# A change to a kernel

A Trainium2 kernel in Tile for eight cores. Each change is traced through the code before it is run; then its result is given, and at the end why.

## The inputs

From the reference program:

~~~python
D_MODEL = 1024
BATCH = 1
SEQ = 1024
DEPTH = 1
CTX_LEN = 256
GRID_W = 64
D_MIX = D_MODEL
RET_HEADS = 4
RET_DK = 64
RET_DV = 128
D_RET_QK = RET_HEADS * RET_DK
D_RET_V = RET_HEADS * RET_DV
FOURIER_GROUPS = 4
FOURIER_CH = 128
D_FOURIER = FOURIER_GROUPS * FOURIER_CH
D_IN = 2 * D_RET_QK + 3 * D_RET_V + D_FOURIER
D_FF = 2816
RET_CHUNK = 128
ROPE_BASE = 10000.0
N_MOD = 9
EPS = 1e-6
kernel_name = "hybrid_retention_fourier_macaron_dit_block"
_drawn_inputs = setup_float32
def setup_float32(seed: int = 0) -> dict:
    key = jax.random.key(0)
    ks = jax.random.split(key, 18)
    f32 = jnp.float32
    nrm = lambda k, shape, s: (jax.random.normal(k, shape, f32) * s)
    gain = lambda k, shape: 1.0 + 0.02 * jax.random.normal(k, shape, f32)
    base_decay = jnp.log(1.0 - 2.0 ** (-5.0 - jnp.arange(RET_HEADS, dtype=f32)))
    ret_log_decay = base_decay[None, None, :] * (1.0 + 0.05 * jax.random.normal(ks[11], (DEPTH, 2, RET_HEADS), f32))
    return {
        "x": nrm(ks[0], (BATCH, SEQ, D_MODEL), 1.0),
        "c": nrm(ks[1], (BATCH, D_MODEL), 1.0),
        "ctx": nrm(ks[2], (BATCH, CTX_LEN, D_MODEL), 1.0),
        "c_ctx": nrm(ks[3], (D_MODEL,), 1.0),
        "w_mod": nrm(ks[4], (DEPTH, D_MODEL, N_MOD * D_MODEL), 0.5 * D_MODEL ** -0.5),
        "b_mod": nrm(ks[5], (DEPTH, N_MOD * D_MODEL), 0.02),
        "norm_ffn1": gain(ks[6], (DEPTH, D_MODEL)),
        "w13_ffn1": nrm(ks[7], (DEPTH, D_MODEL, 2 * D_FF), D_MODEL ** -0.5),
        "w2_ffn1": nrm(ks[8], (DEPTH, D_FF, D_MODEL), D_FF ** -0.5),
        "norm_mix": gain(ks[9], (DEPTH, D_MODEL)),
        "w_in": nrm(ks[10], (DEPTH, D_MODEL, D_IN), D_MODEL ** -0.5),
        "ret_log_decay": ret_log_decay,
        "w_out": nrm(ks[12], (DEPTH, D_MIX, D_MODEL), D_MIX ** -0.5),
        "norm_ffn2": gain(ks[13], (DEPTH, D_MODEL)),
        "w13_ffn2": nrm(ks[14], (DEPTH, D_MODEL, 2 * D_FF), D_MODEL ** -0.5),
        "w2_ffn2": nrm(ks[15], (DEPTH, D_FF, D_MODEL), D_FF ** -0.5),
        "norm_final": gain(ks[16], (D_MODEL,)),
    }
def setup_float32(seed=0):
    import zlib
    import numpy as np
    out = dict(_drawn_inputs(seed))
    spreads = {}
    factors = {'norm_ffn1': 8.0, 'norm_mix': 32.967, 'norm_ffn2': 22.326, 'norm_final': 8.366}
    for name, (base, spread) in spreads.items():
        noise = np.random.default_rng([zlib.crc32(name.encode()), seed]).standard_normal(out[name].shape)
        drawn = base * np.exp(spread * noise) if base else spread * noise
        out[name] = __import__('jax').numpy.asarray(drawn.astype(out[name].dtype))
    for name, factor in factors.items():
        out[name] = (out[name] * factor).astype(out[name].dtype)
    return out
def setup_inputs():
    return {k: jnp.asarray(v).astype(jnp.bfloat16) for k, v in setup_float32(0).items()}
~~~

## The kernel

This version passes the check below. Parts that the changes do not touch are left out, as marked.

~~~python
from contextlib import ExitStack
import numpy as np
from concourse import mybir, bass
from concourse.libnrt import logical_to_physical_core_id, get_dma_mask_from_physical, PhysicalAddress
ALL = [list(range(8))]
BF = mybir.dt.bfloat16
F32 = mybir.dt.float32
ACT = mybir.ActivationFunctionType
OP = mybir.AluOpType
EPS = 1e-6
NJ = 11
def input_shard_spec():
    return {}
def _np_bf16(a):
    import ml_dtypes
    return np.asarray(a, dtype=np.float32).astype(ml_dtypes.bfloat16)
KC_D, KC_L, KC_XI, KC_Z, KC_ZC, KC_F0, KC_F1 = 0, 128, 256, 384, 385, 393, 394
KC_P0, KC_P1, KC_Q0, KC_Q1, KC_OH, KC_ROPE, KC_N = 395, 396, 397, 398, 399, 407, 407 + 192
def _core_consts():
    out = np.zeros((8, 128, KC_N), np.float32)
    m = np.arange(128)[:, None]
    c = np.arange(128)[None, :]
    inv = 10000.0 ** (-np.arange(16, dtype=np.float32) / 16)
    for r in range(8):
        p = r % 2
        d = (c - m) if p == 0 else (m - c)
        out[r, :, KC_D:KC_D + 128] = np.maximum(d, 0)
        out[r, :, KC_L:KC_L + 128] = 0.125 * (d >= 0)
        out[r, :, KC_XI:KC_XI + 128] = (c + 1) if p == 0 else (128 - c)
        out[r, :, KC_Z] = (127 - np.arange(128)) if p == 0 else np.arange(128)
        mm = 32 * np.arange(8)[None, :] + np.arange(32)[:, None]
        out[r, 0:32, KC_ZC:KC_ZC + 8] = (255 - mm) if p == 0 else mm
        f0, f1 = float(p == 0), float(p == 1)
        out[r, :, KC_F0], out[r, :, KC_F1] = f0, f1
# ... lines 35 to 38 left out
        t = 128 * r + np.arange(128)
        ang = np.concatenate([(t // 64)[:, None] * inv, (t % 64)[:, None] * inv], axis=-1)
        cs, sn = np.cos(ang), np.sin(ang)
        out[r, :, KC_ROPE:KC_ROPE + 64] = np.concatenate([cs, cs], axis=-1)
        out[r, :, KC_ROPE + 64:KC_ROPE + 128] = np.concatenate([-sn, sn], axis=-1)
    return out.reshape(1024, KC_N)
def _dft_tables():
    n = np.arange(1024)
    th = 2 * np.pi * ((n[:, None] * n[None, :]) % 1024) / 1024
    c, s = np.cos(th) / 32, np.sin(th) / 32
    tab = np.stack([c.reshape(1024, 2, 512), s.reshape(1024, 2, 512)], axis=0)
    return _np_bf16(tab.transpose(2, 0, 1, 3).reshape(4 * 1024, 512))
# ... lines 51 to 64 left out
SYNC = mybir.DependencyInfo(mybir.DependencyClass.Sync, mybir.DependencyReason.DATA)
def kernel(tc, ins, outs):
    with ExitStack() as ctx:
        _body(ctx, tc, ins, outs)
def _body(ctx, tc, ins, outs):
# ... lines 70 to 78 left out
    def pace(inst, depth=2):
        if len(paced) >= depth:
            after(inst, paced[-depth])
        paced.append(inst)
        return inst
    def after(inst, *gates):
        for g in gates:
            tc.add_manual_dep(inst.ins, g.ins.name, SYNC, reason="pace")
    with tc.manual_schedule(), tc.sbuf_pool(name="sb", bufs=1) as sb, tc.sbuf_pool(name="wk", bufs=2) as wk, \
            tc.psum_pool(name="psA", bufs=2) as psA, tc.psum_pool(name="psB", bufs=4) as psB:
        def T(shape, dt, name, tag=None):
            return sb.tile(shape, dt, name=name, tag=tag or name)
        def L(shape, dt, name, tag=None):
            return late.tile(shape, dt, name=name, tag=tag or name)
        def PA(shape, dt, name):
            return psA.tile(shape, dt, name=name, tag="A")
        def PB(shape, dt, name):
            return psB.tile(shape, dt, name=name, tag="B")
        def dummy_act(func):
            nc.scalar.activation(dumm[:], epst[:], func)
        def warm(ps, n, last=512):
            for i in range(n):
                w = 512 if i < n - 1 else last
                nc.tensor.matmul(ps[:, 0:w], ident, cht[:, 0:w], start=True, stop=True)
        epst = T([128, 1], F32, "epst")
        nc.vector.memset(epst[:], EPS)
# ... lines 105 to 111 left out
        rA = T([64, 8, 256], BF, "rA")
        rB = T([128, 8, 192], BF, "rB")
        rX = T([32, 8, 192], BF, "rX")
        rC = T([128, 8, 128], BF, "rC")
# ... lines 116 to 120 left out
        vec = early.tile([16, 128], BF, name="vec")
        vn1 = early.tile([8, 128], BF, name="vn1")
        vn = early.tile([24, 128], BF, name="vn")
        bm = early.tile([72, 128], BF, name="bm")
# ... lines 125 to 128 left out
        nc.scalar.dma_start(out=cht[:], in_=ch_d[:, :])
        chG, chT, ident, ones = (cht[:, i * 128:(i + 1) * 128] for i in range(4))
        dummy_act(ACT.Silu)
        nc.scalar.activation(vec[:], vec[:], ACT.Silu)
        dummy_act(ACT.Sqrt)
        nc.gpsimd.dma_start(out=vn1[:], in_=row(ins["norm_ffn1"][0]))
        nc.gpsimd.dma_start(out=bm[:], in_=row(ins["b_mod"][0]))
        xo = early.tile([128, 1024], BF, name="xo")
        xp = early.tile([128, 1024], BF, name="xp")
        xc = early.tile([64, 1024], BF, name="xc")
        nc.sync.dma_start(out=xo[:], in_=ins["x"][0, bass.ds(pid * 128, 128), :])
        nc.sync.dma_start(out=xp[:], in_=ins["x"][0, bass.ds(mate * 128, 128), :])
        nc.sync.dma_start(out=xc[0:32, :], in_=ins["ctx"][0, bass.ds(pid * 32, 32), :])
        nc.sync.dma_start(out=xc[32:64, :], in_=ins["ctx"][0, bass.ds(mate * 32, 32), :])
        wm1 = early.tile([128, 8, 256], BF, name="wm1")
        wmv = ins["w_mod"][0].rearrange("(k p) n -> p k n", p=128)
        nc.sync.dma_start(out=wm1[:], in_=wmv[:, :, bass.ds(pid * 256, 256)])
        def new_w13():
            return [T([128, 8, 2, 256 if i < 5 else 128], BF, f"w13_{i}", f"w13_{i}") for i in range(6)]
        def new_w2():
            return [T([128, 2 if i < 5 else 1, 1024], BF, f"w2_{i}", f"w2_{i}") for i in range(6)]
        w13t, w2t = new_w13(), new_w2()
        def load_w13(name, i, w13t):
            v = ins[name][0].rearrange("(k p) n -> p k n", p=128)
            n = 256 if i < 5 else 128
            return [nc.sync.dma_start(out=w13t[i][:, :, ab, :],
                                      in_=v[:, :, bass.ds(par * 1408 + ab * 2816 + i * 256, n)])
                    for ab in range(2)]
        def load_w2(name, i, w2t):
            n = 2 if i < 5 else 1
            v = ins[name][0][bass.ds(par * 1408 + i * 256, 128 * n), :]
            return nc.sync.dma_start(out=w2t[i][:], in_=v.rearrange("(j p) d -> p j d", p=128))
        wm2 = early.tile([128, 8, 896], BF, name="wm2")
# ... lines 162 to 182 left out
        win_tags = {0: "w13_0", 1: "w13_1", 4: "w13_2", 2: "win_d0", 3: "win_d1"}
        wint = {}
        wiv = ins["w_in"][0].rearrange("(k p) n -> p k n", p=128)
        def load_win(i, *gates, ks=(0, 1)):
            if ks[0] == 0:
                wint[i] = T([128, 8, 512], BF, f"win_{i}", win_tags[i])
            for hk in ks:
                after(pace(nc.sync.dma_start(out=wint[i][:, 4 * hk:4 * hk + 4, :],
                                             in_=wiv[:, 4 * hk:4 * hk + 4, i * 512:(i + 1) * 512])), *gates)
        wo = T([128, 8, 1024], BF, "wo")
        wov = ins["w_out"][0].rearrange("(k p) n -> p k n", p=128)
        def load_wo(q, gate):
            after(pace(nc.sync.dma_start(out=wo[:, 2 * q:2 * q + 2, :], in_=wov[:, 2 * q:2 * q + 2, :])), gate)
        late_stack = ctx.enter_context(ExitStack())
        shared = [t[:] for t in (all1, all2, *rsA, *rsB, rA, rB, rX, rC, rY, rF, xcat)]
        with tc.collective(replica_groups=ALL, shared_outs=shared, sems=16) as cc:
            sems = list(cc.sems)
            nsem = [0]
            def bcast(cc, sems, dst, src, **kw):
                s = nsem[0]
                nsem[0] += 1
                inc = cc.remote_dma_broadcast_einops(dst, src, remote_sem=sems[s], **kw)
                cc.wait_inc(sems[s], inc, acquire=[dst])
            def a2a(dst, src):
                bcast(cc, sems, dst[:], src[:], rearrange="R p S f -> S p R f")
            def pair_send(cc, sems, dst, src):
                s = nsem[0]
                nsem[0] += 1
                for arm in tc.SwitchCoreId([mybir.EngineType.Pool], n=128):
                    r = arm.logical % 8
                    peer = logical_to_physical_core_id(arm.logical - r + (r ^ 1), 0, trn_type="TRN2")
                    pa = PhysicalAddress.from_phys(peer)
                    mask = get_dma_mask_from_physical(arm.pa.phys, peer)
                    cc.remote_dma(dst, src, remote_sem=sems[s], pid=pa.pnc, routing_id=pa.rid,
                                  dma_engine_mask=mask)
                cc.wait_inc(sems[s], 16, acquire=[dst])
            ssq = T([128, 3], F32, "ssq")
            nc.vector.memset(ssq[:], 1.0)
            h = T([128, 8, 160], F32, "h")
            vT_ps = PB([128, 16], BF, "vT_ps")
            nc.tensor.transpose(vT_ps[:], vec[:], ident[0:16, 0:16])
            condT = T([128, 2, 8], BF, "condT")
            nc.vector.tensor_copy(condT[:], vT_ps[:].rearrange("p (s k) -> p s k", s=2))
            junk = early.tile([128, 1024], BF, name="junk")
            junk2 = early.tile([128, 1024], BF, name="junk2")
            nc.scalar.activation(junk[:], xo[:], ACT.Square, accum_out=ssq[:, 0:1])
            nc.vector.scalar_tensor_tensor(junk2[:], xp[:], 1.0, xp[:], op0=OP.mult, op1=OP.mult, accum_out=ssq[:, 1:2])
            xraw = [PB([128, 4, 160], BF, "xraw") for _ in range(2)]
            for k in range(8):
                nc.tensor.transpose(xraw[k // 4][:, k % 4, 32:160], xo[:, k * 128:(k + 1) * 128], ident)
            nc.scalar.activation(junk[0:64, :], xc[:], ACT.Square, accum_out=ssq[0:64, 2:3])
            for k in range(8):
                nc.tensor.transpose(xraw[k // 4][:, k % 4, 0:32], xc[0:32, k * 128:(k + 1) * 128], ident[0:32, 0:32])
            nc.scalar.activation(ssq[:], ssq[:], ACT.Sqrt, bias=epst[:], scale=1.0 / 1024)
            nc.vector.reciprocal(ssq[:], ssq[:])
            xr = [early.tile([128 if i < 2 else 64, 1024], BF, name=f"xr{i}") for i in range(3)]
            nc.vector.tensor_scalar(xr[0][:], xo[:], ssq[:, 0:1], None, op0=OP.mult)
            nc.vector.tensor_scalar(xr[1][:], xp[:], ssq[:, 1:2], None, op0=OP.mult)
            bT_ps = PB([128, 80], BF, "bT_ps")
            nc.tensor.transpose(bT_ps[:, 0:72], bm[:], ident[0:72, 0:72])
            nc.tensor.transpose(bT_ps[:, 72:80], vn1[:], ident[0:8, 0:8])
            ab0 = PA([128, 2, 512], F32, "ab")
            warm(ab0[:, 0, :], 4)
            m1_ps = PB([128, 2, 2], F32, "m1_ps")
            for b in range(2):
                for k in range(8):
                    nc.tensor.matmul(m1_ps[:, b, :], wm1[:, k, b * 128:(b + 1) * 128], condT[:, :, k],
                                     start=(k == 0), stop=(k == 7))
            dummy_act(ACT.Silu)
            mine1 = T([128, 4], F32, "mine1")
            mine1_i = nc.vector.tensor_copy(mine1[:], m1_ps[:].rearrange("p a b -> p (a b)"))
            after(w13_k[2], mine1_i)
            bcast(cc, sems, all1[:], mine1[:], repeat="R p f -> S p R f")
            nc.vector.tensor_scalar(xr[2][:], xc[:], ssq[0:64, 2:3], None, op0=OP.mult)
            xT = PA([128, 2, 8, 128], BF, "xT")
            xTc = PB([128, 8, 64], BF, "xTc")
            for i, dst in ((0, xT[:, 0]), (1, xT[:, 1]), (2, xTc)):
                for k in range(8):
                    n = 64 if i == 2 else 128
                    nc.tensor.transpose(dst[:, k, :], xr[i][:, k * 128:(k + 1) * 128], ident[0:n, 0:n])
            bT = T([128, 72], F32, "bT")
            nc.vector.tensor_copy(bT[:], bT_ps[:, 0:72])
            gT = T([128, 4, 8], F32, "gT")
            nc.vector.tensor_copy(gT[:, 0, :], bT_ps[:, 72:80])
            MT = T([128, 9, 8, 2], F32, "MT")
            mview = MT[:].rearrange("p j k s -> p (j k) s")
# ... lines 269 to 271 left out
            def scale_table(i, j):
                nc.vector.scalar_tensor_tensor(At[:, i], MT[:, j], 1.0,
                                               gT[:, i, :].unsqueeze(2).to_broadcast([128, 8, 2]),
                                               op0=OP.add, op1=OP.mult)
            scale_table(0, 1)
            xm = early.tile([128, 8, 2, 160], BF, name="xm")
            for k in range(8):
                am, bmm = At[:, 0, k, 0:1], MT[:, 0, k, 0:1]
                ac, bc = At[:, 0, k, 1:2], MT[:, 0, k, 1:2]
                nc.vector.tensor_scalar(xm[:, k, :, 32:160], xT[:, :, k, :], am, bmm, op0=OP.mult, op1=OP.add)
                nc.scalar.activation(xm[:, k, :, 0:32], xTc[:, k, :].rearrange("p (a b) -> p a b", a=2), ACT.Identity,
                                     bias=bc, scale=ac)
            hT = T([128, NJ, 320], BF, "hT")
            def mods2():
                m2_ps = PB([128, 7, 2], F32, "m2_ps")
                for b in range(7):
                    for k in range(8):
                        nc.tensor.matmul(m2_ps[:, b, :], wm2[:, k, b * 128:(b + 1) * 128], condT[:, :, k],
                                         start=(k == 0), stop=(k == 7))
                mine2 = T([128, 14], F32, "mine2")
                nc.vector.tensor_copy(mine2[:], m2_ps[:].rearrange("p a b -> p (a b)"))
                bcast(cc, sems, all2[:], mine2[:], repeat="R p f -> S p R f")
            for j in range(NJ):
                ab = PA([128, 2, 512], F32, "ab") if j else ab0
                wt = w13t[j // 2]
                order = [(s, k) for k in range(8) for s in range(2)] if j == 0 else [(s, k) for s in range(2) for k in range(8)]
                for s, k in order:
                    nc.tensor.matmul(ab[:, s, 0:320], wt[:, k, s, (j % 2) * 128:(j % 2) * 128 + 128],
                                     xm[:, k, :, :], start=(k == 0), stop=(k == 7))
                if j == 0:
                    for half in range(2):
                        nc.vector.tensor_copy(h[:, half * 4:half * 4 + 4, :], xraw[half][:])
                sl = wk.tile([128, 320], F32, name="sl", tag="sl")
                nc.scalar.activation(sl[:, 0:320], ab[:, 0, 0:320], ACT.Silu)
                nc.vector.tensor_tensor(hT[:, j, 0:320], sl[:, 0:320], ab[:, 1, 0:320], op=OP.mult)
                if j == 7:
                    mods2()
                    vT2 = PB([128, 24], BF, "vT2")
                    nc.tensor.transpose(vT2[:], vn[:], ident[0:24, 0:24])
                    nc.vector.tensor_copy(gT[:, 1:4, :], vT2[:].rearrange("p (s k) -> p s k", s=3))
                if j == 5:
                    for i in (0, 1, 4):
                        load_win(i)
            nc.vector.tensor_tensor(mview[:, 16:72, :], all2[:].rearrange("p r (b s) -> p (r b) s", s=2),
                                    bT[:, 16:72].unsqueeze(2).to_broadcast([128, 56, 2]), op=OP.add)
            scale_table(1, 4)
            scale_table(2, 7)
            gates = T([128, 2, 8, 2], F32, "gates")
            nc.vector.tensor_scalar(gates[:, 0], MT[:, 2], 0.5, None, op0=OP.mult)
            nc.vector.tensor_scalar(gates[:, 1], MT[:, 8], 0.5, None, op0=OP.mult)
            lgf = T([128, 8], F32, "lgf")
            lg = T([128, 1], F32, "lg")
            nc.vector.tensor_tensor(lgf[:], lgall[:], kc[:, KC_OH:KC_OH + 8], op=OP.mult)
# ... lines 325 to 335 left out
            xi_t = T([64, 128], F32, "xi_t")
            zeta = T([128, 2], F32, "zeta")
            zetac = T([32, 8], F32, "zetac")
            nc.vector.tensor_copy(xi_t[:], dec_all[0:64, 128:256])
            for i in range(2):
                nc.vector.tensor_scalar(zeta[:, i:i + 1], dec_all[:, 256:257], 0.125, fl[i], op0=OP.mult, op1=OP.mult)
            nc.vector.tensor_scalar(zetac[:], dec_all[0:32, 257:265], 0.125, None, op0=OP.mult)
            early_cm.__exit__(None, None, None)
            late = late_stack.enter_context(tc.sbuf_pool(name="late", bufs=1, reuse_waits="tile"))
            class Norm:
                def __init__(self, name, pool, sq, lo, n):
                    self.n, self.sq, self.lo = n, sq, lo
                    self.nm = pool([128, 512], F32, "nm")
                    self.rt = T([128, 1], F32, f"rt_{name}")
                    self.rb = self.nm[:, 256:256 + n]
                def sums(self):
                    n = self.n
                    for d in range(8):
                        nc.tensor.matmul(self.nm[0:n, 0:1], self.sq[:, d, self.lo:self.lo + n], ones[:, 0:1],
                                         start=(d == 0), stop=(d == 7))
                    nc.scalar.activation(self.rt[0:n], self.nm[0:n, 0:1], ACT.Sqrt, bias=epst[0:n], scale=1.0 / 1024)
                def root(self):
                    n = self.n
                    nc.vector.reciprocal(self.rt[0:n], self.rt[0:n])
                    self.dg = wk.tile([128, 128], F32, name="dg", tag="dg")
                    nc.vector.tensor_scalar(self.dg[0:n, 0:n], ident[0:n, 0:n], self.rt[0:n], None, op0=OP.mult)
                def rows(self):
                    n = self.n
                    nc.tensor.matmul(self.rb, onesf[0:n, :], self.dg[0:n, 0:n], start=True, stop=True)
                def scaled(self, lo, q):
                    n = self.n
                    tn = wk.tile([128, 4, 96], F32, name="tn", tag="tn")
                    nc.vector.tensor_tensor(tn[:, :, 0:n], h[:, 4 * q:4 * q + 4, lo:lo + n],
                                            self.rb.unsqueeze(1).to_broadcast([128, 4, n]), op=OP.mult)
                    return tn
                def modulate(self, dst, lo, ai, bi, segs, qs=(0, 1)):
                    for q in qs:
                        tn = self.scaled(lo, q)
                        for dd in range(4):
                            d = 4 * q + dd
                            for (a, b, s) in segs:
                                sc_, bi_ = At[:, ai, d, s:s + 1], MT[:, bi, d, s:s + 1]
                                if (dd + s) % 2 == 1:
                                    nc.scalar.activation(dst(d, a, b), tn[:, dd, a:b], ACT.Identity, bias=bi_, scale=sc_)
                                else:
                                    self.final = nc.vector.tensor_scalar(dst(d, a, b), tn[:, dd, a:b], sc_, bi_, op0=OP.mult, op1=OP.add)
            class Down:
                def __init__(self, cc, sems, w2t, mov, n, lo, segs, gate, sq, recv, snd):
                    self.__dict__.update(locals())
                    self.per = 8 // len(recv)
                    self.held = ()
                def step(self, d):
                    n, lo, per = self.n, self.lo, self.per
                    y = PB([128, 512], F32, "y")
                    for j in range(NJ):
                        nc.tensor.matmul(y[:, 0:2 * n], self.w2t[j // 2][:, j % 2, d * 128:(d + 1) * 128],
                                         self.mov(j), start=(j == 0), stop=(j == NJ - 1))
                    c, o_ = d // per, d % per
                    for (a, b, s) in self.segs:
                        self.last = nc.scalar.activation(self.snd[c][:, o_, a:b], y[:, n + a:n + b], ACT.Copy, scale=self.gate[:, d, s:s + 1])
                    if o_ == per - 1 and c not in self.held:
                        pair_send(self.cc, self.sems, self.recv[c][:], self.snd[c][:])
# ... lines 398 to 400 left out
                def join(self, c):
                    r = slice(c * self.per, (c + 1) * self.per)
                    hv = h[:, r, self.lo:self.lo + self.n]
                    nc.vector.tensor_tensor(hv, self.recv[c][:], hv, op=OP.add)
                    nc.scalar.activation(self.sq[:, r, 0:self.n], hv, ACT.Square)
# ... lines 406 to 409 left out
            hT3 = hT[:].rearrange("p j (i c) -> p j i c", i=2)
            xn = T([128, 8, 160], BF, "xn")
            segsA, segsB = ((0, 32, 1), (32, 96, 0)), ((0, 64, 0),)
            dA = Down(cc, sems, w2t, lambda j: hT3[:, j, :, 0:96], 96, 0, segsA, gates[:, 0], sqA, rsA, sndA)
            dB = Down(cc, sems, w2t, lambda j: hT3[:, j, :, 96:160], 64, 96, segsB, gates[:, 0], sqB, rsB, sndB)
            xnA = lambda d, a, b: xn[:, d, a:b]
            for d in range(8):
                dA.step(d)
                if d == 3:
                    dummy_act(ACT.Sqrt)
            for d in range(8):
                dB.step(d)
                if d == 0:
                    dA.join(0)
                if d == 3:
                    dA.join(1)
                    nA = Norm("A", PA, sqA, 0, 96)
                if d == 5:
                    dB.join(0)
                if d == 6:
                    nA.sums()
                    nA.root()
            nA.rows()
            ckp = PB([128, 512], F32, "ckp")
            warm(ckp[:], 4)
            nA.modulate(xnA, 0, 1, 3, segsA, (0,))
            dB.join(1)
            dB.join(2)
            load_win(2, dB.last)
            for q in range(2):
                load_wo(q, dB.last)
            load_win(3, dB.last, ks=(0,))
            dft = [T([128, 8, 512], BF, f"dft_{i}", f"w13_{3 + i}") for i in range(2)]
            sA = L([64, 8, 256], BF, "sA")
            sB = L([128, 8, 192], BF, "sB")
            sX = L([32, 8, 192], BF, "sX")
            sC = L([128, 8, 128], BF, "sC")
            G = L([128, 8, 128], BF, "G")
            dup = lambda ap, n: ap.unsqueeze(2).to_broadcast([ap.shape[0], 4, 2, n])
            sh = lambda ap: ap.rearrange("p (h t) f -> p h t f", t=2)
            cvp = PB([128, 512], F32, "cvp")
            cvp2 = PB([128, 512], F32, "kps")
            def ctx_proj(ps, w, lo, ks):
                for k in ks:
                    nc.tensor.matmul(ps[0:32, 0:512 - lo], xn[:, k, 0:32], wint[w][:, k, lo:512], start=(k == 0), stop=(k == 7))
            uT = PA([128, 4, 128], F32, "uT")
            def u_proj(g, lo):
                for k in range(8):
                    nc.tensor.matmul(uT[:, g, lo:lo + 64], wint[4][:, k, g * 128:(g + 1) * 128],
                                     xn[:, k, 32 + lo:96 + lo], start=(k == 0), stop=(k == 7))
            ctx_proj(ckp, 0, 256, range(0, 4))
            dB.join(3)
            nB = Norm("B", PB, sqB, 0, 64)
            nB.sums()
            ctx_proj(cvp, 1, 0, range(0, 3))
            warm(cvp2[:], 2)
            nA.modulate(xnA, 0, 1, 3, segsA, (1,))
            nB.root()
# ... lines 468 to 470 left out
            for g in range(4):
                u_proj(g, 0)
            nB.modulate(lambda d, a, b: xn[:, d, 96 + a:96 + b], 96, 1, 3, segsB)
            for t in range(2):
                nc.scalar.activation(sh(sX[:, :, 0:64])[:, :, t, :], ckp[0:32, 0:256].rearrange("p (h f) -> p h f", h=4), ACT.Copy)
            for t in range(2):
                nc.scalar.activation(sh(sX[:, :, 64:192])[:, :, t, :], cvp[0:32, :].rearrange("p (h f) -> p h f", h=4), ACT.Copy)
            a2a(rX, sX)
            kps = cvp2[:, 0:256]
            for k in range(8):
                nc.tensor.matmul(kps, xn[:, k, 32:160], wint[0][:, k, 256:512], start=(k == 0), stop=(k == 7))
            vps = [PB([128, 256], F32, "vps") for _ in range(2)]
            for i in range(2):
                for k in range(8):
                    nc.tensor.matmul(vps[i][:], xn[:, k, 32:160], wint[1][:, k, 256 * i:256 * i + 256], start=(k == 0), stop=(k == 7))
            qps = PA([128, 256], F32, "qps")
            for k in range(8):
                nc.tensor.matmul(qps[:], xn[:, k, 32:160], wint[0][:, k, 0:256], start=(k == 0), stop=(k == 7))
            def load_dft(cs, hk, gate):
                after(pace(nc.sync.dma_start(out=dft[cs][:, 4 * hk:4 * hk + 4, :],
                                             in_=dft_d[bass.ds(par * 2048 + cs * 1024 + hk * 512, 512), :]
                                             .rearrange("(k p) n -> p k n", p=128))), gate)
            rc = L([128, 8, 64], F32, "rc")
            rsn = L([128, 8, 2, 32], F32, "rsn")
            qkr = L([128, 8, 64], BF, "qkr")
            for half, ps in ((1, kps), (0, qps[:])):
                hs = slice(4 * half, 4 * half + 4)
                ps4 = ps.rearrange("p (h t d) -> p h t d", h=4, t=2)
                cosb = kc[:, KC_ROPE:KC_ROPE + 64].unsqueeze(1).to_broadcast([128, 4, 64])
                rot_i = nc.vector.tensor_tensor(rc[:, hs, :], ps.rearrange("p (h d) -> p h d", h=4), cosb, op=OP.mult)
                for t in range(2):
                    sb_ = kc[:, KC_ROPE + 64 + 32 * t:KC_ROPE + 96 + 32 * t].unsqueeze(1).to_broadcast([128, 4, 32])
                    nc.vector.tensor_tensor(rsn[:, hs, t, :], ps4[:, :, 1 - t, :], sb_, op=OP.mult)
                nc.vector.tensor_tensor(qkr[:, hs, :], rc[:, hs, :], rsn[:, hs].rearrange("p h t d -> p h (t d)"), op=OP.add)
                if half:
                    load_dft(0, 0, rot_i)
                else:
                    load_dft(0, 1, rot_i)
                    nc.gpsimd.tensor_copy(sh(sB[:, :, 0:64]), dup(qkr[:, 4:8, :], 64))
                    kzx = L([32, 8, 64], BF, "kzx")
                    nc.vector.tensor_tensor(kzx[:], rX[:, :, 0:64], zetac[:].unsqueeze(2).to_broadcast([32, 8, 64]), op=OP.mult)
            for i in range(2):
                for t in range(2):
                    nc.scalar.activation(sh(sB[:, :, 64:192])[:, 2 * i:2 * i + 2, t, :],
                                         vps[i][:].rearrange("p (h f) -> p h f", h=2), ACT.Copy)
            a2a(rB, sB)
            qkT = [PB([64, 4, 128], BF, "qkT") for _ in range(2)]
            for i in range(4):
                nc.tensor.transpose(qkT[1][:, i, :], qkr[:, 4 + i, :], ident)
            for g in range(4):
                u_proj(g, 64)
            for i in range(4):
                nc.tensor.transpose(qkT[0][:, i, :], qkr[:, i, :], ident)
            uTs = L([128, 4, 128], BF, "uTs")
            nc.scalar.activation(uTs[:], uT[:], ACT.Copy)
            uc = PB([128, 4, 128], F32, "uc")
            for g in range(4):
                nc.tensor.matmul(uc[:, g, :], uTs[:, g, :], chG, start=True, stop=True)
            nc.vector.tensor_copy(sh(sA[:, :, 128:256]), dup(qkT[1][:], 128))
            nc.vector.tensor_copy(sh(sA[:, :, 0:128]), dup(qkT[0][:], 128))
            a2a(rA, sA)
            for t in range(2):
                nc.scalar.activation(sh(sC[:])[:, :, t, :], uc[:], ACT.Copy)
            a2a(rC, sC)
            dummy_act(ACT.Silu)
            def gate_proj(t):
                gp = PB([128, 4, 128], F32, "gp")
                for h_ in range(4):
                    for k in range(8):
                        nc.tensor.matmul(gp[:, h_, :], wint[2 + t][:, k, h_ * 128:(h_ + 1) * 128], xn[:, k, 32:160],
                                         start=(k == 0), stop=(k == 7))
                nc.scalar.activation(sh(G[:])[:, :, t, :], gp[:], ACT.Silu)
            kz = L([128, 2, 8, 64], BF, "kz")
            for i in range(2):
                kz_i = nc.vector.tensor_scalar(kz[:, i], rB[:, :, 0:64], zeta[:, i:i + 1], None, op0=OP.mult)
            s0p = PB([64, 128], F32, "s0p")
            for c in range(8):
                nc.tensor.matmul(s0p[:], kzx[:, c, :], rX[:, c, 64:192], start=(c == 0), stop=(c == 7))
            u = PA([64, 8, 128], F32, "u")
            for c in range(8):
                nc.tensor.matmul(u[:, c, :], kz[:, 0, c, :], rB[:, c, 64:192], start=True, stop=False)
                nc.tensor.matmul(u[:, c, :], kz[:, 1, 7 - c, :], rB[:, 7 - c, 64:192], start=False, stop=True)
            sc = PA([128, 8, 128], F32, "sc")
            for c in range(8):
                nc.tensor.matmul(sc[:, c, :], rA[:, c, 128:256], rA[:, c, 0:128], start=True, stop=True)
            Sf = L([64, 8, 128], F32, "Sf")
            Sp = L([64, 2, 8, 128], BF, "Sp")
            qxi = L([64, 8, 128], BF, "qxi")
            scT = L([128, 8, 128], BF, "scT")
            xiv = xi_t[:].unsqueeze(1).to_broadcast([64, 4, 128])
            for i in range(2):
                nc.gpsimd.tensor_tensor(qxi[:, 4 * i:4 * i + 4], rA[:, 4 * i:4 * i + 4, 0:128], xiv, op=OP.mult)
            nc.vector.tensor_copy(Sf[:, 0, :], s0p[:])
            def chain(i):
                nc.vector.scalar_tensor_tensor(Sf[:, i + 1, :], Sf[:, i, :], decay[0:64], u[:, i, :], op0=OP.mult, op1=OP.add)
            def mask(i):
                r = slice(2 * i, 2 * i + 2)
                return nc.vector.tensor_tensor(scT[:, r, :], sc[:, r, :], maskT[:].unsqueeze(1).to_broadcast([128, 2, 128]), op=OP.mult)
            def flagged(i, way):
                r = slice(4 * i, 4 * i + 4)
                if way == 0 or i == 0:
                    nc.scalar.activation(Sp[:, way, r, :], Sf[:, r, :], ACT.Copy, scale=fl[way][0:64])
                else:
                    nc.vector.tensor_scalar(Sp[:, way, r, :], Sf[:, r, :], fl[way][0:64], None, op0=OP.mult)
            for i in range(3):
                chain(i)
            flagged(0, 0)
            flagged(0, 1)
            for i in range(3, 7):
                mask(i - 3)
                chain(i)
            flagged(1, 0)
            flagged(1, 1)
            gate_proj(0)
            dummy_act(ACT.Sqrt)
            for hk in range(2):
                load_dft(1, hk, kz_i)
            load_win(3, kz_i, ks=(1,))
            for q in range(2, 4):
                load_wo(q, kz_i)
            w13u, w2u = new_w13(), new_w2()
            loads = load_w13("w13_ffn2", 0, w13u)
            o = [PB([128, 4, 128], F32, "o") for _ in range(2)]
            for i in range(2):
                for c in range(4 * i, 4 * i + 4):
                    nc.tensor.matmul(o[i][:, c % 4, :], scT[:, c, :], rB[:, c, 64:192], start=(c % 4 == 0), stop=False)
            for c in range(8):
                oc = o[c // 4][:, c % 4, :]
                nc.tensor.matmul(oc, qxi[:, c, :], Sp[:, 0, c, :], start=False, stop=False)
                nc.tensor.matmul(oc, qxi[:, c, :], Sp[:, 1, 7 - c, :], start=False, stop=(c % 4 == 3))
            sY = L([128, 8, 128], BF, "sY")
            sF = L([128, 8, 128], BF, "sF")
            X = PB([128, 512], F32, "X")
            Y = PB([128, 512], F32, "Y")
            def token_dft(ps, cs, cr):
                for c in cr:
                    nc.tensor.matmul(ps[:], rC[:, c, :], dft[cs][:, c, :], start=(c == 0), stop=(c == 7))
            token_dft(X, 0, range(8))
            st = L([128, 8, 6], F32, "st")
            mv = L([128, 8, 2], F32, "mv")
            nb = L([128, 8], F32, "nb")
            yg = L([128, 8, 128], BF, "yg", "rsn")
            yT = [PA([128, 4, 128], BF, "yT") for _ in range(2)]
            half = lambda i: range(4 * i, 4 * i + 4)
            def gn_stats(i):
                for c in half(i):
                    nc.vector.bn_stats(st[:, c, :], o[i][:, c % 4, :])
            def gn_aggr(i):
                for c in half(i):
                    nc.vector.bn_aggr(mv[:, c, :], st[:, c, :])
                rng = slice(4 * i, 4 * i + 4)
                nc.scalar.activation(mv[:, rng, 1], mv[:, rng, 1], ACT.Sqrt, bias=epst[:])
            def gn_scale(i):
                rng = slice(4 * i, 4 * i + 4)
                nc.vector.reciprocal(mv[:, rng, 1], mv[:, rng, 1])
                nc.vector.scalar_tensor_tensor(nb[:, rng], mv[:, rng, 0], -1.0, mv[:, rng, 1], op0=OP.mult, op1=OP.mult)
            def gn_norm(c):
                nc.scalar.activation(yg[:, c, :], o[c // 4][:, c % 4, :], ACT.Identity, bias=nb[:, c:c + 1], scale=mv[:, c, 1:2])
# ... lines 629 to 637 left out
            for c in half(1):
                nc.vector.tensor_scalar(yg[:, c, :], o[1][:, c % 4, :], mv[:, c, 0:1], mv[:, c, 1:2],
                                        op0=OP.subtract, op1=OP.mult)
            def turn_y(i):
                for c in half(i):
                    nc.tensor.transpose(yT[i][:, c % 4, :], yg[:, c, :], ident)
            token_dft(Y, 1, range(4))
            turn_y(0)
            token_dft(Y, 1, range(4, 6))
            turn_y(1)
            token_dft(Y, 1, range(6, 8))
            nc.scalar.activation(sY[:, 0:4, :], yT[0][:], ACT.Copy)
            nc.vector.tensor_copy(sY[:, 4:8, :], yT[1][:])
            a2a(rY, sY)
            tx = [L([128, 4, 128], F32, f"tx{i}") for i in range(2)]
            for i in range(2):
                nc.scalar.activation(tx[i][:], X[:].rearrange("p (a b) -> p a b", a=4), ACT.Copy,
                                     scale=kc[:, KC_P0 + i:KC_P0 + i + 1])
            for i in range(2):
                nc.vector.scalar_tensor_tensor(sF[:, 4 * i:4 * i + 4, :], Y[:].rearrange("p (a b) -> p a b", a=4),
                                               kc[:, KC_Q0 + i:KC_Q0 + i + 1], tx[i][:], op0=OP.mult, op1=OP.add)
            a2a(rF, sF)
            dummy_act(ACT.Silu)
            gate_proj(1)
            dummy_act(ACT.Sqrt)
            z = L([128, 8, 128], BF, "z")
            zg = L([128, 8, 128], BF, "zg")
            nc.vector.tensor_tensor(zg[:], rY[:], G[:], op=OP.mult)
            zf = L([128, 4, 128], BF, "zf")
            sh2 = lambda t: t[:].rearrange("p (h t) f -> p h t f", t=2)
            nc.vector.tensor_tensor(z[:, 0:4, :], sh2(zg)[:, :, 0, :], sh2(zg)[:, :, 1, :], op=OP.add)
            ho = [PB([128, 8, 64], F32, "ho") for _ in range(2)]
            def w_out(p, ks):
                for d in range(8):
                    for k in ks:
                        nc.tensor.matmul(ho[p][:, d, :], wo[:, k, d * 128:(d + 1) * 128], z[:, k, 64 * p:64 * p + 64],
                                         start=(d == 0 and k == 0), stop=(d == 7 and k == 7))
            w_out(0, range(0, 4))
            z_i = nc.vector.tensor_tensor(zf[:], sh2(rF)[:, :, 0, :], sh2(rF)[:, :, 1, :], op=OP.add)
            zp = PB([128, 4, 128], F32, "zp")
            nc.tensor.matmul(zp[:].rearrange("p h f -> p (h f)"), chT, zf[:].rearrange("p h f -> p (h f)"), start=True, stop=True)
            nc.scalar.activation(z[:, 4:8, :], zp[:], ACT.Copy)
            w_out(1, range(0, 4))
            sq2 = L([128, 8, 128], BF, "sq2", "sC")
            n2 = [Norm(f"m{p}", PA, sq2, 64 * p, 64) for p in range(2)]
            tno = L([128, 8, 64], F32, "tno")
            def mul_out(p):
                nc.vector.tensor_tensor(tno[:], ho[p][:], MT[:, 5, :, 0].unsqueeze(2).to_broadcast([128, 8, 64]), op=OP.mult)
            def add_out(p, q):
                dq = slice(4 * q, 4 * q + 4)
                hv = h[:, dq, 32 + 64 * p:96 + 64 * p]
                nc.vector.tensor_tensor(hv, tno[:, dq, :], hv, op=OP.add)
                nc.scalar.activation(sq2[:, dq, 64 * p:64 * p + 64], hv, ACT.Square)
            def mod_send(p):
                n2[p].modulate(lambda d, a, b: xcat[:, p, 0, d, a:b], 32 + 64 * p, 2, 6, segsB)
                pair_send(cc, sems, xcat[:, p, 1], xcat[:, p, 0])
            for p in range(2):
                w_out(p, range(4, 8))
            ab_f = PB([128, 2, 256], F32, "ab4")
            wtile = ab_f[:].rearrange("p a b -> p (a b)")
            warm(wtile, 2)
            mul_out(0)
            add_out(0, 0)
# ... lines 701 to 703 left out
            n2[0].rows()
            warm(wtile, 9)
            mod_send(0)
            mul_out(1)
# ... lines 708 to 711 left out
            def up2(a, b, j, ps):
                wt = w13u[j // 2]
                for s, dst in enumerate((a, b)):
                    for k in range(8):
                        lhs = wt[:, k, s, (j % 2) * 128:(j % 2) * 128 + 128]
                        if ps is None:
                            nc.tensor.matmul(dst[:, 0:256], lhs, xcat[:, :, :, k, :], start=(k == 0), stop=(k == 7))
                        else:
                            nc.tensor.matmul(dst[:, 128 * ps:128 * ps + 128], lhs, xcat[:, ps, :, k, :],
                                             start=(k == 0), stop=(k == 7))
            def act2(a, b, j):
                sl = wk.tile([128, 320], F32, name="sl", tag="sl")
                nc.scalar.activation(sl[:, 0:256], a[:, 0:256], ACT.Silu)
                nc.vector.tensor_tensor(hT[:, j, 0:256], sl[:, 0:256], b[:, 0:256], op=OP.mult)
            abs_ = [ab_f] + [PB([128, 2, 256], F32, "ab4") for _ in range(3)] + [PA([128, 2, 512], F32, "ab2") for _ in range(2)]
            n2[1].sums()
            n2[1].root()
# ... lines 729 to 732 left out
            mod_send(1)
            dummy_act(ACT.Silu)
            for i, x in enumerate(loads):
                after(pace(x), z_i if i < 5 else n2[0].final if i < 7 else n2[1].final)
        late_stack.close()
        last = late_stack.enter_context(tc.sbuf_pool(name="last", bufs=1, reuse_waits="tile"))
        def Z(shape, dt, name):
            return last.tile(shape, dt, name=name)
# ... lines 741 to 744 left out
        with tc.collective(replica_groups=ALL, shared_outs=[t[:] for t in (*rs2A, *rs2B)] + [fin_all[:, p] for p in range(2)], sems=10) as cc:
# ... lines 746 to 750 left out
            for j in range(6, NJ):
                ab = PA([128, 2, 512], F32, "ab2")
                up2(ab[:, 0, :], ab[:, 1, :], j, None)
                act2(ab[:, 0, :], ab[:, 1, :], j)
            dummy_act(ACT.Sqrt)
            ov = out[0].rearrange("(r p t) d -> p t r d", p=2, t=64)
            class Last(Down):
                def __init__(self, p, rs):
                    per = 8 // len(rs)
                    snd = [Z([128, per, 64], BF, f"snd2_{p}_{i}") for i in range(len(rs))]
                    sq3 = Z([128, 8, 64], BF, f"sq3_{p}")
                    Down.__init__(self, cc, sems, w2u, lambda j: hT[:, j, 128 * p:128 * p + 128], 64, 32 + 64 * p, segsB,
                                  gates[:, 1], sq3, rs, snd)
                    self.p = p
                    self.fT = Z([128, 8, 64], BF, f"fT{p}")
                    self.fin = Z([64, 1024], BF, f"fin{p}")
                def sums(self, *cs):
                    if 0 in cs:
                        self.nm = PB([128, 512], F32, "nm")
                    for d in [d for c in cs for d in range(c * self.per, (c + 1) * self.per)]:
                        nc.tensor.matmul(self.nm[0:64, 0:1], self.sq[:, d, :], ones[:, 0:1], start=(d == 0), stop=(d == 7))
                def join(self, c):
                    Down.join(self, c)
                    r = slice(c * self.per, (c + 1) * self.per)
                    nc.vector.tensor_tensor(self.fT[:, r, :], h[:, r, self.lo:self.lo + 64],
                                            gT[:, 3, r].unsqueeze(2).to_broadcast([128, self.per, 64]), op=OP.mult)
                def turn(self, c):
                    if c == 0:
                        self.fps = [PA([64, 8, 128], BF, "fps") for _ in range(2)]
                    for d in range(c * self.per, (c + 1) * self.per):
                        nc.tensor.transpose(self.fps[d // 5][:, d % 5, :], self.fT[:, d, :], ident)
                def finish(self):
                    p = self.p
                    nm = self.nm
                    rt = Z([64, 1], F32, f"rtf_{p}")
                    nc.scalar.activation(rt[:], nm[0:64, 0:1], ACT.Sqrt, bias=epst[0:64], scale=1.0 / 1024)
                    nc.vector.reciprocal(rt[:], rt[:])
                    fv = self.fin[:].rearrange("p (a b) -> p a b", a=8)
                    nc.vector.tensor_scalar(fv[:, 0:5, :], self.fps[0][:, 0:5, :], rt[:], None, op0=OP.mult)
                    nc.scalar.activation(fv[:, 5:8, :], self.fps[1][:, 0:3, :], ACT.Copy, scale=rt[:])
                def store(self):
                    p = self.p
                    for arm in tc.SwitchCoreId([mybir.EngineType.Pool], n=128):
                        zero = arm.logical - arm.logical % 8
                        if arm.logical == zero:
                            for q in range(2):
                                inc = sum(bin(link(zero + t, zero)[1]).count("1") for t in range(4 * q, 4 * q + 4))
                                cc.wait_inc(sems[self.s + q], inc, acquire=[fin_all[:, p, 4 * q:4 * q + 4]])
                    for arm in tc.SwitchCoreId([mybir.EngineType.SP], n=128):
                        if arm.logical % 8 == 0:
                            for q in range(2):
                                nc.sync.dma_start(out=ov[p, :, 4 * q:4 * q + 4], in_=fin_all[:, p, 4 * q:4 * q + 4])
            def link(a, b):
                pa, pb = (logical_to_physical_core_id(x, 0, trn_type="TRN2") for x in (a, b))
                return PhysicalAddress.from_phys(pb), get_dma_mask_from_physical(pa, pb)
# ... lines 806 to 854 left out
~~~

## The check

Each version is built for the chip and then run in the instruction-level simulator with its race detector on. The run must end, and the outputs must be finite and agree with the reference within bounds. A version can fail by a data race, a semaphore race, a deadlock, NaN or inf, wrong values, a read of memory that it has not written, or a refusal by the build. The simulator fills memory that was never written with NaN and refuses most reads of bytes that still belong to an earlier tile. Tile gives a tile its slot at its first write; tiles of one tag take their slots in the order in which the code first writes them, while other ready work may be reordered; a deadlock over slots is found when the kernel is built.

## Change 1, to the kernel above

~~~diff
--- before.py
+++ after.py
@@ -231,8 +231,6 @@
             for k in range(8):
                 nc.tensor.transpose(xraw[k // 4][:, k % 4, 32:160], xo[:, k * 128:(k + 1) * 128], ident)
             nc.scalar.activation(junk[0:64, :], xc[:], ACT.Square, accum_out=ssq[0:64, 2:3])
-            for k in range(8):
-                nc.tensor.transpose(xraw[k // 4][:, k % 4, 0:32], xc[0:32, k * 128:(k + 1) * 128], ident[0:32, 0:32])
             nc.scalar.activation(ssq[:], ssq[:], ACT.Sqrt, bias=epst[:], scale=1.0 / 1024)
             nc.vector.reciprocal(ssq[:], ssq[:])
             xr = [early.tile([128 if i < 2 else 64, 1024], BF, name=f"xr{i}") for i in range(3)]
@@ -242,7 +240,7 @@
             nc.tensor.transpose(bT_ps[:, 0:72], bm[:], ident[0:72, 0:72])
             nc.tensor.transpose(bT_ps[:, 72:80], vn1[:], ident[0:8, 0:8])
             ab0 = PA([128, 2, 512], F32, "ab")
-            warm(ab0[:, 0, :], 4)
+            warm(ab0[:, 0, :], 5)
             m1_ps = PB([128, 2, 2], F32, "m1_ps")
             for b in range(2):
                 for k in range(8):
@@ -298,7 +296,10 @@
                 for s, k in order:
                     nc.tensor.matmul(ab[:, s, 0:320], wt[:, k, s, (j % 2) * 128:(j % 2) * 128 + 128],
                                      xm[:, k, :, :], start=(k == 0), stop=(k == 7))
-                if j == 0:
+                if j == 1:
+                    for k in range(8):
+                        nc.tensor.transpose(xraw[k // 4][:, k % 4, 0:32], xc[0:32, k * 128:(k + 1) * 128], ident[0:32, 0:32])
+                if j == 2:
                     for half in range(2):
                         nc.vector.tensor_copy(h[:, half * 4:half * 4 + 4, :], xraw[half][:])
                 sl = wk.tile([128, 320], F32, name="sl", tag="sl")
@@ -504,11 +505,10 @@
                 nc.vector.tensor_tensor(qkr[:, hs, :], rc[:, hs, :], rsn[:, hs].rearrange("p h t d -> p h (t d)"), op=OP.add)
                 if half:
                     load_dft(0, 0, rot_i)
-                else:
-                    load_dft(0, 1, rot_i)
                     nc.gpsimd.tensor_copy(sh(sB[:, :, 0:64]), dup(qkr[:, 4:8, :], 64))
                     kzx = L([32, 8, 64], BF, "kzx")
                     nc.vector.tensor_tensor(kzx[:], rX[:, :, 0:64], zetac[:].unsqueeze(2).to_broadcast([32, 8, 64]), op=OP.mult)
+            load_dft(0, 1, rot_i)
             for i in range(2):
                 for t in range(2):
                     nc.scalar.activation(sh(sB[:, :, 64:192])[:, 2 * i:2 * i + 2, t, :],
@@ -527,22 +527,22 @@
             for g in range(4):
                 nc.tensor.matmul(uc[:, g, :], uTs[:, g, :], chG, start=True, stop=True)
             nc.vector.tensor_copy(sh(sA[:, :, 128:256]), dup(qkT[1][:], 128))
+            kz = L([128, 2, 8, 64], BF, "kz")
+            for i in range(2):
+                kz_i = nc.vector.tensor_scalar(kz[:, i], rB[:, :, 0:64], zeta[:, i:i + 1], None, op0=OP.mult)
             nc.vector.tensor_copy(sh(sA[:, :, 0:128]), dup(qkT[0][:], 128))
             a2a(rA, sA)
             for t in range(2):
                 nc.scalar.activation(sh(sC[:])[:, :, t, :], uc[:], ACT.Copy)
             a2a(rC, sC)
             dummy_act(ACT.Silu)
-            def gate_proj(t):
-                gp = PB([128, 4, 128], F32, "gp")
-                for h_ in range(4):
+            def gate_proj(t, h0, h1):
+                gp = PB([128, h1 - h0, 128], F32, "gp")
+                for h_ in range(h0, h1):
                     for k in range(8):
-                        nc.tensor.matmul(gp[:, h_, :], wint[2 + t][:, k, h_ * 128:(h_ + 1) * 128], xn[:, k, 32:160],
+                        nc.tensor.matmul(gp[:, h_ - h0, :], wint[2 + t][:, k, h_ * 128:(h_ + 1) * 128], xn[:, k, 32:160],
                                          start=(k == 0), stop=(k == 7))
-                nc.scalar.activation(sh(G[:])[:, :, t, :], gp[:], ACT.Silu)
-            kz = L([128, 2, 8, 64], BF, "kz")
-            for i in range(2):
-                kz_i = nc.vector.tensor_scalar(kz[:, i], rB[:, :, 0:64], zeta[:, i:i + 1], None, op0=OP.mult)
+                nc.scalar.activation(sh(G[:])[:, h0:h1, t, :], gp[:], ACT.Silu)
             s0p = PB([64, 128], F32, "s0p")
             for c in range(8):
                 nc.tensor.matmul(s0p[:], kzx[:, c, :], rX[:, c, 64:192], start=(c == 0), stop=(c == 7))
@@ -581,7 +581,8 @@
                 chain(i)
             flagged(1, 0)
             flagged(1, 1)
-            gate_proj(0)
+            gate_proj(0, 0, 4)
+            gate_proj(1, 0, 2)
             dummy_act(ACT.Sqrt)
             for hk in range(2):
                 load_dft(1, hk, kz_i)
@@ -658,7 +659,7 @@
                                                kc[:, KC_Q0 + i:KC_Q0 + i + 1], tx[i][:], op0=OP.mult, op1=OP.add)
             a2a(rF, sF)
             dummy_act(ACT.Silu)
-            gate_proj(1)
+            gate_proj(1, 2, 4)
             dummy_act(ACT.Sqrt)
             z = L([128, 8, 128], BF, "z")
             zg = L([128, 8, 128], BF, "zg")
~~~

### Trace

1. The diff, hunk by hunk.
 - H1 removes the eight context transposes into `xraw[..][:, :, 0:32]` (tag "B").
 - H2 makes `warm(ab0[:, 0, :], 4)` five matmuls (tag "A").
 - H3 puts the transposes at `j == 1` and the copy `xraw` → `h` at `j == 2`.
 - H4 moves the `sB` key copy and `kzx` into the `half == 1` trip and puts `load_dft(0, 1, rot_i)` after the loop.
 - H5 moves `kz` up, between the two `sA` copies, and gives `gate_proj` a head range `h0, h1`.
 - H6 calls `gate_proj(0, 0, 4)` and `gate_proj(1, 0, 2)` before the second batch of loads.
 - H7 leaves `gate_proj(1, 2, 4)` at the old place.

2. H1 and H3, data. `xraw[k // 4][:, k % 4, 0:32]` is written for k=0 (tile 0, row 0), k=4 (tile 1, row 0), k=7 (tile 1, row 3), from `xc[0:32, ...]`. `xc` sits in `early`, which is closed by `early_cm.__exit__` after the j loop, so its bytes stand at j=1. The copy at j=2 then reads all 160 columns, 32:160 from the early transposes and 0:32 from the new place. `h` is first read in `dA.step(0)`, long after. Each row is 320 bytes, so both the start and the 32-element run are whole 4-byte words, and the pairwise 2-byte writes land where they are named. A transpose clears the bank's written-bits, but nothing accumulates in that bank. The data closes.

3. H1 and H3, slots of tag "B" (four). First writes: `vT_ps`, `xraw0`, `xraw1`, `bT_ps` fill four. `m1_ps` takes the slot that the copy to `condT` frees. `xTc` needs a fifth tenancy: could it wait on `xraw0`, now held to j=2? The `mine1` copy has ended the use of `m1_ps` before the `xTc` transposes in code order, and slots come from a free pool, so `xTc` can take that one. Peak holders are `xraw0`, `xraw1`, `bT_ps`, `xTc`: four. The next user is `m2_ps` at j=7, after the j=2 copy. A strictly rotating allocator would be another matter, since `xTc` would wait on transposes behind it on TensorE; with a free pool this does not arise.

4. H2. `cht[:, 0:w]` with w=512 covers the four 128-column parts `chG, chT, ident, ones`. The output `ab0[:, 0, :]` is 512 fp32, one bank. Each matmul has `start=True`, and the j=0 matmuls start afresh. Closes.

5. H4. The loop goes `((1, kps), (0, qps[:]))`. In the first trip hs is 4:8, so `qkr[:, 4:8, :]` is written just before `nc.gpsimd.tensor_copy(sh(sB[:, :, 0:64]), dup(qkr[:, 4:8, :], 64))`; all operands are in SBUF, legal for GpSimd. `kzx` reads `rX`, whose `a2a(rX, sX)` stands earlier with its `wait_inc(..., acquire=[dst])`. Could VectorE stall for ever there, before the query rotation? `sX` on every core comes from ScalarE copies of `ckp` and `cvp`, which need nothing behind `kzx`. After the loop `rot_i` is the half-0 instruction, the same gate as before. Closes.

6. H5, `kz`. It reads `rB[:, :, 0:64]` after `a2a(rB, sB)`, and `zeta` is written long before. It now precedes the copy to `sA[:, :, 0:128]` on VectorE. Does any core's `rB` depend on a peer's `rA`? `sB` comes from `qkr[:, 4:8]` and `vps`, both earlier, and the send of `rB` precedes that of `rA`. No cycle. The semaphore numbers, taken in call order rX, rB, rA, rC, are unchanged.

7. H5, the new `gate_proj`. `gp` is `[128, h1 - h0, 128]`: 2048 bytes for (0,4), 1024 for (0,2) and (2,4). The destination `sh(G[:])[:, h0:h1, t, :]` is `[128, h1 - h0, 128]`, matching. Call (1,0,2) fills heads 0 and 1 of t=1, call (1,2,4) heads 2 and 3, so `G` is whole before `zg`. Two more "B" tenancies end at their Silu. Shapes close.

8. H6, operands of the moved call. With t=1 the weight is `wint[2 + t]`, that is `wint[3]`, read as `wint[3][:, k, h_ * 128:(h_ + 1) * 128]` for k in 0..7. Who writes it, and where?
 - `load_win(3, dB.last, ks=(0,))`, after `dB.join(2)`, makes the tile `T([128, 8, 512], BF, "win_3", "win_d1")` and loads hk=0, which is `[:, 0:4, :]`.
 - `load_win(3, kz_i, ks=(1,))` loads hk=1, `[:, 4:8, :]`. In the new code this stands after `gate_proj(1, 0, 2)`:
   `gate_proj(0, 0, 4)` / `gate_proj(1, 0, 2)` / `dummy_act(ACT.Sqrt)` / `load_dft(1, hk, kz_i)` / `load_win(3, kz_i, ks=(1,))`.

9. By hand, h_=0: k=0 and k=3 read rows 0 and 3, loaded. k=4 reads `wint[3][:, 4, 0:128]`, for which no write precedes in the code. k=7 is the same, and so for h_=1. Could the dependency tracking put the DMA first? Dependencies follow access history in code order: the matmul finds no earlier writer of rows 4:8, and the later DMA becomes a write after that read, so it waits for the matmul. Moving `kz_i` up does not help, since the `load_win` line itself did not move. In the earlier code `gate_proj(1)` came after `a2a(rF, sF)`, behind this load, so all eight rows were there.

10. Could rows 4:8 hold other bytes? The tile is the first use printed of tag "win_d1", in pool `sb`, and `win_tags` gives that tag to index 3 alone. The left-out lines 468 to 470 could in principle hold a load, but the later `ks=(1,)` call would then be redundant. So the rows are unwritten when TensorE takes them as stationary operand, four of the eight k steps for two heads on every core. If the read were let through, NaN would pass through Silu into `G`, `zg`, `z` and the output.

11. H7: `gate_proj(1, 2, 4)` runs after the load and is sound.

12. Ranking. The read of `wint[3][:, 4:8, 0:256]` before its load is certain on every schedule. The slot question in step 3 is only possible, and closes with a free pool. The forecast is a read of never-written memory; NaN in the output is the later symptom of the same fault.

Verdict before the run: it reads memory that it has not written, or goes out of bounds (chance of passing: 3 in 100).

### Result

The version read memory that it had not written, or went out of bounds.

~~~text
concourse.bass_interp.WorkerFailure: Worker process crashed during simulation: 1 (exit code 1), 2 (exit code 1), 3 (exit code 1), 4 (exit code 1), 5 (exit code 1), 7 (exit code 1), 8 (exit code 1)
Worker 1 raised RuntimeError: Attempt to read data for sbuf tensor win_3_1723 (id: 102) accessed memory that's uninitialized
(The other workers' errors are in this exception's `raised`, and on stderr.)
~~~

## Trying a fix

Steps 8 and 9 found this fault: `win_3_1723` in worker 1's message is the tile `win_3`, whose rows 4:8 `gate_proj(1, 0, 2)` reads unwritten. The hk=1 load must precede that call in code; moving the load keeps the two heads early, before `dummy_act(ACT.Sqrt)`.

~~~diff
--- before.py
+++ after.py
@@ -583,9 +583,9 @@
             flagged(1, 1)
             gate_proj(0, 0, 4)
+            load_win(3, kz_i, ks=(1,))
             gate_proj(1, 0, 2)
             dummy_act(ACT.Sqrt)
             for hk in range(2):
                 load_dft(1, hk, kz_i)
-            load_win(3, kz_i, ks=(1,))
             for q in range(2, 4):
                 load_wo(q, kz_i)
~~~

With the load first in code, the matmuls on rows 4:8 wait for its DMA, and `gate_proj(1, 2, 4)` stays covered. The load waits on `kz_i` and on earlier paced loads, none of which needs this projection, so no cycle appears. The pacing order of one `win_3` and two `dft_1` loads changes, with no new tile or byte. A later fault hidden by the stopped simulation remains possible but looks unlikely. Chance of passing: 90 in 100.

The patched version passed the check.

The run confirms that with the `[:, 4:8, :]` load placed ahead of `gate_proj(1, 0, 2)` the version passes; it was not run on a chip. The patch cures the fault and keeps every hunk of the change. It gives up only load order: the two `dft_1` loads now stand behind this `win_3` load. The call could instead have gone below the load. No run tested a hunk alone.

## Why change 1 failed

The deciding rule is that a read depends only on writes traced before it, so a load written later in the code cannot supply it. It comes from Tile's dependency tracking and is borne out by the message. In the passing kernel `gate_proj(1)` stood after `a2a(rF, sF)`, below both halves of the load.

A chip would be harmed too: the code orders the read ahead of the load, so TensorE would use stale bytes as weights (not run).

The trace in hindsight. Steps 8 and 9 decided it. One count is off and one is loose. In step 3 `xTc` is called a "fifth tenancy", but after `vT_ps`, `xraw0`, `xraw1`, `bT_ps` and `m1_ps` it is the sixth; the argument about free slots does not change. The other is step 7, if it is counted against the old code: "Two more "B" tenancies"; the changed code makes three `gate_proj` calls against two, so one more. Step 10 rested partly on left-out lines 468 to 470; the message settles that no load of those rows hid there. Step 3 left slot allocation conditional on a free pool; the patched version keeps the moved transposes and the j = 2 copy, so it is settled that the build and the simulator accept them. No second fault appeared.

To carry over. When a change moves a reader of a tile ahead of other code, list every load or other write that supplies the bytes it reads, part by part where the tile is loaded in parts, and check that each stands before the new place of the read, for the last loop index as well as the first.
